# A change to a kernel

A Trainium2 kernel in raw Bass for eight cores. Each change is traced through the code before it is run; then its result is given, and at the end why.

## The inputs

From the reference program:

~~~python
D_MODEL = 1024
BATCH = 8
SEQ = 2048
DEPTH = 2
MEM_LEN = 256
POOL_GROUPS = 4
POOL_GROUP_DIM = D_MODEL // 16
POOL_WIDTH = POOL_GROUPS * POOL_GROUP_DIM
POOL_WINDOWS = (2, 4, 8, 16)
FOX_HEADS = 8
FOX_HEAD_DIM = 64
FOX_WIDTH = FOX_HEADS * FOX_HEAD_DIM
Q_BLOCK = 128
SGU_GROUPS = 4
SGU_GROUP_DIM = D_MODEL // 16
SGU_WIDTH = SGU_GROUPS * SGU_GROUP_DIM
SGU_CHUNK = 128
N_BRANCH = 3
OFF_A = 0
OFF_Q = OFF_A + POOL_WIDTH
OFF_K = OFF_Q + FOX_WIDTH
OFF_V = OFF_K + FOX_WIDTH
OFF_F = OFF_V + FOX_WIDTH
OFF_C = OFF_F + FOX_HEADS
OFF_G = OFF_C + 2 * SGU_WIDTH
N_IN = OFF_G + N_BRANCH * D_MODEL
XATTN_HEADS = 4
XATTN_HEAD_DIM = D_MODEL // XATTN_HEADS
D_FF = 4 * D_MODEL
EPS = 1e-6
NEG = -1e30
kernel_name = "hybrid_pool_fox_sgu_gated_block"
def setup_inputs(seed: int = 0) -> dict:
    key = jax.random.key(seed)
    ks = jax.random.split(key, 24)
    L, D = DEPTH, D_MODEL
    nrm = lambda k, shape, fan_in: jax.random.normal(k, shape, jnp.float32) * (fan_in ** -0.5)
    gain = lambda k, shape: 1.0 + 0.05 * jax.random.normal(k, shape, jnp.float32)
    b_forget = jnp.linspace(1.0, 6.0, FOX_HEADS, dtype=jnp.float32)[None, :] + 0.1 * jax.random.normal(ks[3], (L, FOX_HEADS), jnp.float32)
    return {
        "x": jax.random.normal(ks[0], (BATCH, SEQ, D), jnp.float32),
        "mem": jax.random.normal(ks[1], (BATCH, MEM_LEN, D), jnp.float32),
        "norm_mix_g": gain(ks[2], (L, D)),
        "w_in": nrm(ks[4], (L, D, N_IN), D),
        "b_forget": b_forget,
        "pool_w": nrm(ks[5], (L, POOL_GROUPS, POOL_GROUP_DIM, POOL_GROUP_DIM), POOL_GROUP_DIM),
        "pool_scale": gain(ks[6], (L, POOL_WIDTH)),
        "sgu_norm_g": gain(ks[7], (L, SGU_WIDTH)),
        "sgu_w": nrm(ks[8], (L, SGU_GROUPS, SGU_CHUNK, SGU_CHUNK), SGU_CHUNK),
        "sgu_b": gain(ks[9], (L, SGU_GROUPS, SGU_CHUNK)),
        "w_branch_a": nrm(ks[10], (L, POOL_WIDTH, D), POOL_WIDTH),
        "w_branch_b": nrm(ks[11], (L, FOX_WIDTH, D), FOX_WIDTH),
        "w_branch_c": nrm(ks[12], (L, SGU_WIDTH, D), SGU_WIDTH),
        "b_gate": 0.01 * jax.random.normal(ks[13], (L, N_BRANCH * D), jnp.float32),
        "w_out": nrm(ks[14], (L, D, D), D),
        "norm_xattn_g": gain(ks[15], (L, D)),
        "norm_mem_g": gain(ks[16], (L, D)),
        "w_xq": nrm(ks[17], (L, D, D), D),
        "w_xkv": nrm(ks[18], (L, D, 2 * D), D),
        "w_xo": nrm(ks[19], (L, D, D), D),
        "norm_ffn_g": gain(ks[20], (L, D)),
        "w_ff1": nrm(ks[21], (L, D, D_FF), D),
        "w_ff2": nrm(ks[22], (L, D_FF, D), D_FF),
        "final_norm_g": gain(ks[23], (D,)),
    }
~~~

## The kernel

This version passes the check below. Parts that the changes do not touch are left out, as marked.

~~~python
import numpy as np
from contextlib import ExitStack
import concourse.bass as bass
import concourse.mybir as mybir
from concourse.bass_utils import run_bass_kernel_spmd
F32 = mybir.dt.float32
BF16 = mybir.dt.bfloat16
AF = mybir.ActivationFunctionType
ALU = mybir.AluOpType
D = 1024
S = 2048
DEPTH = 2
MEM = 256
TT = 512
NTT = S // TT
OFF_A, OFF_Q, OFF_K, OFF_V, OFF_F, OFF_C, OFF_G = 0, 256, 768, 1280, 1792, 1800, 2312
N_IN = 5384
EPS = 1e-6
VPL = 61
NV = VPL * DEPTH + 8
C_ID, C_U, C_INV, C_NEG, NCST = 0, 128, 256, 288, 416
NWS = 7
PAGE = 256
NHC = 4
COLUMNS = {"proj": 2048, "f": 2048, "p1": 2048, "gv": 2048, "gu": 2048, "kv": 2048, "p2": 512, "mix": 600, "turn": 560, "nmm": 512, "wo": 4096,
           "mg": 1024, "mh": 1024, "xs": 8192, "xd": 2048, "xo": 4096, "ff1": 4096}
class Sig:
    def __init__(self, name):
        self.name, self.sem, self.n, self.at = name, None, 0, {}
    def up(self, event, by=1):
        self.n += by
        self.at[event] = self.n
        return by
class Eng:
    def __init__(self, h, dry):
        self.h, self.dry, self.past = h, dry, {}
    def wait_ge(self, sig, event):
        if self.dry:
            return
        v = sig.at[event]
        if self.past.get(sig.name, 0) < v:
            self.past[sig.name] = v
            self.h.wait_ge(sig.sem, v)
class Dry:
    def nothing(self, *a, **k):
        return self
# ... lines 47 to 49 left out
    def __init__(self, items, free=None):
        self.items, self.turn, self.got = list(items), 0, {}
        self.free = {} if free is None else free
    def take(self, user, sig, event):
        i = self.items[self.turn % len(self.items)]
        self.turn += 1
        self.got[user] = (i, self.free.get(i))
        self.free[i] = (sig, event)
class Sigs:
    def __init__(self):
        self.every = []
        def s(name):
            self.every.append(Sig(name))
            return self.every[-1]
# ... lines 64 to 71 left out
        self.prob, self.acopy, self.pacopy = s("prob"), s("acopy"), s("pacopy")
        self.half, self.tanh, self.gvcopy, self.vrs = s("half"), s("tanh"), s("gvcopy"), s("vrs")
        self.kvcopy, self.sig, self.gcopy, self.hcopy = s("kvcopy"), s("sig"), s("gcopy"), s("hcopy")
        self.xprob, self.xln, self.xrden, self.relu = s("xprob"), s("xln"), s("xrden"), s("relu")
# ... lines 76 to 81 left out
        self.cube, self.inner, self.gelu, self.gsq = s("cube"), s("inner"), s("gelu"), s("gsq")
        self.wcm, self.vscaled, self.mixb, self.mixed = s("wcm"), s("vscaled"), s("mixb"), s("mixed")
        self.gated, self.added, self.merged = s("gated"), s("added"), s("merged")
        self.x, self.xpn, self.hid = s("x"), s("xpn"), s("hid")
# ... lines 86 to 90 left out
        self.vecs, self.cst, self.wf, self.wbd, self.wsg, self.sgb = s("vecs"), s("cst"), s("wf"), s("wbd"), s("wsg"), s("sgb")
        self.rows = [[s("rows%d_%d" % (hc, t)) for t in range(NTT)] for hc in range(NHC)]
        self.mem = s("mem")
        self.xsave = [s("xsave%d" % t) for t in range(NTT)]
        self.out = s("out")
def build(n_layers=DEPTH):
    nc = bass.Bass("TRN2", target_bir_lowering=False)
    def din(name, shape):
        return nc.dram_tensor(name, list(shape), F32, kind="ExternalInput").ap()
# ... lines 100 to 118 left out
    outT = nc.dram_tensor("outT", [8, 128, S], F32, kind="ExternalOutput").ap()
    xs_t = nc.dram_tensor("xsave", [8, 128, S], F32).ap()
    total = nc.sbuf_top - nc.sbuf_base - 128
    outer = ExitStack()
    outer.enter_context(nc.sbuf_tensor("slab", [128, total], mybir.dt.uint8))
    base0 = nc.sbuf_base - total
    ps = outer.enter_context(nc.psum_tensor("ps", [128, 8, 512], F32))
    names = {}
    top = [(base0 + PAGE - 1) // PAGE * PAGE]
    def at(name, shape, dt, place):
        names[name] = names.get(name, -1) + 1
        return nc.alloc_sbuf_tensor_at("%s%d" % (name, names[name]), list(shape), dt, offset=place)
    def size(shape, dt):
        n = int(np.prod(shape[1:])) * (4 if dt == F32 else 2)
        return (n + PAGE - 1) // PAGE * PAGE
    def new(name, shape, dt):
        place = top[0]
        top[0] += size(shape, dt)
        assert top[0] <= base0 + total, (name, top[0] - base0 - total)
        return at(name, shape, dt, place)
    class Area:
        def __init__(self, start, n):
            self.at, self.end = start, start + n
        def put(self, name, shape, dt):
            place = self.at
            self.at += size(shape, dt)
            assert self.at <= self.end, (name, self.at - self.end)
            return at(name, shape, dt, place)
    XR = top[0]
    top[0] += 65536
    A = new("A", [128, 8, S], BF16)
    MR = top[0]
    top[0] += 32768
    CR = top[0]
    top[0] += 32768
    WS = top[0]
# ... lines 155 to 158 left out
    TB = top[0]
# ... lines 160 to 183 left out
    MT = xa.at
# ... lines 185 to 206 left out
    wsg = at("wsg", [128, 4, 128], F32, mr.at - 2048)
    wcm = mr.put("wcm", [128, 4, 128], BF16)
    bT = mr.put("bT", [128, 2, 128], F32)
    mg = at("mg", [128, 8, S], BF16, MR)
# ... lines 211 to 220 left out
    G = at("G", [128, 8, D], BF16, CR)
    H = at("H", [128, 8, D], BF16, CR + 16384)
# ... lines 223 to 225 left out
    def col(i):
        return vecs[:, i:i + 1]
    def cols(t):
        return slice(t * TT, (t + 1) * TT)
    def at3(a, c):
        return a.rearrange("p (a c) -> p a c", c=c)
# ... lines 232 to 235 left out
        def __init__(self, items, oldest=False):
            self.last = 0
            self.items, self.turn, self.oldest = [i if isinstance(i, tuple) else (i,) for i in items], 0, oldest
# ... lines 239 to 261 left out
    def begin_loads():
        while wanted and slots:
            name = wanted.pop(0)
            w_at[name] = slots.pop(0)
            plan.append(("load", name))
            if name[0] == "qkv" and name[3] == 1 and name[1:3] == (0, 0):
                plan.append(("wf", 0))
            if name[0] == "qkv" and name[3] == 2:
                for which in range(3):
                    plan.append(("load2", name[:3] + (which,)))
    def want(name, pieces, done, after=()):
        w_src[name] = (pieces, after)
        ending[done[0]] = (name, done[1], done[2])
        wanted.append(name)
    def step(*what):
        if what[0] == "free":
            held.discard(what[1])
            return
        plan.append(what)
        if what in ending:
            name, sig, event = ending[what]
            slots.append((w_at[name][0], (sig, event)))
            begin_loads()
    def steps(*whats):
        for what in whats:
            step(*what)
    def cols256(src, q):
        return [(slice(0, 8), slice(0, 256), src[:, q * 256:q * 256 + 256])]
    def norm(n, src, gcol, dst, ready, ring, tw=TT, pair=(), dst_free=()):
        norm_of[n] = (src, gcol, dst, ready, tw, pair, dst_free, 4 if pair else 8)
        ring_of[n] = ring
        Rsr.take(n, s.normed, (n, 7))
    def nsq(n, lo=0, hi=8):
        pair = norm_of[n][5]
        for i in range(lo, hi):
            if pair:
                Tr.take(("nsq", n, i), s.gsum if pair[i // 2] == "pool" else s.dsum, (n, i // 2))
                step("nsq", n, i)
            else:
                Sqr.take((n, i), s.pnorm, (n, i))
                step("nsq", n, i)
    def nadd(n, lo, hi):
        for j in range(lo, hi):
            Sqr.take((n, j), s.pnorm, (n, j))
            step("nadd", n, j)
    def nmm(n, lo=0, hi=None):
        if lo == 0 and n in ring_of:
            take(ring_of[n], ("norm", n), s.rstd, n)
            held.add(bank["norm", n][0])
        for j in range(lo, norm_of[n][7] if hi is None else hi):
            step("nmm", n, j)
    def nend(n):
        step("nrs", n)
        held.discard(bank["norm", n][0])
        ended[bank["norm", n][0]] = len(plan)
        for dc in range(8):
            step("nout", n, dc)
    def sides(n):
        if norm_of[n][5]:
            units = [(3.4, lambda: nsq(n, 0, 2))] + [(3.4, lambda i=i: (nadd(n, i - 1, i), nsq(n, 2 * i, 2 * i + 2))) for i in (1, 2, 3)]
            units += [(3.4, lambda: nadd(n, 3, 4)), (4, lambda: nmm(n, 0, 4))]
        else:
            units = [(1.6, lambda: nsq(n, 0, 2)), (1.6, lambda: nsq(n, 2, 4))]
            units += [(1.6, lambda i=i: (nmm(n, i, i + 1), nsq(n, i + 4, i + 5) if i < 4 else None)) for i in range(8)]
        def mean():
            step("nrs", n)
            held.discard(bank["norm", n][0])
            ended[bank["norm", n][0]] = len(plan)
        return units + [(0, mean)] + [(2 if dc else 6, lambda dc=dc: step("nout", n, dc)) for dc in range(8)]
# ... lines 331 to 344 left out
    def weight(groups):
        return sum(f[0] for f in groups)
    PAIR = ("pool", "dve", "pool", "dve")
    def work(a):
        n = 0
        for st in plan[a:]:
            if st[0] == "score":
                n += 2 * (512 - max(0, st[4] - 4 * st[3]) * 128)
            elif st[0] == "value":
                n += 2 * 72 * (4 - max(0, st[4] - 4 * st[3]))
            elif st[0] == "ff2":
                n += 8 * st[6]
            else:
                n += COLUMNS.get(st[0], 0)
        return n / 1000
    def mix_norm(l, t, ring):
        n = ("mix", l, t)
        if l == 0:
            ready, free = [(s.xin[t][dc], "first") for dc in range(8)], []
        else:
            ready = [(s.x, ("ff2", l - 1, 3, dc, t, 0)) for dc in range(8)]
            free = [(s.ff1, (l - 1, 3, 3, 1, t))]
        norm(n, lambda dc: xt[t][:, dc, :], l * VPL, lambda dc: A[:, dc, cols(t)], ready, ring,
             pair=PAIR if l else (), dst_free=free)
        return n
    def x_norm(what, l, t, ring, pair):
        n = (what, l, t)
        if what == "xat":
            ready, gcol, free = [(s.x, ("wo", l, dc, t)) for dc in range(8)], l * VPL + 36, (s.gate, (l, 7, t, 2))
        else:
            ready, gcol, free = [(s.x, ("xo", l, dc, t)) for dc in range(8)], l * VPL + 52, (s.xscore, (l, t, 3))
        norm(n, lambda dc: xt[t][:, dc, :], gcol, lambda dc: A[:, dc, cols(t)], ready, ring, pair=pair, dst_free=[free])
        return n
    def qkv(l, hc, t, ring, parts="qkv"):
        def one(what):
            e = (l, hc, t)
            take(ring, (what,) + e, {"q": s.qdone, "k": s.kcopy if hc == 0 else s.kdone, "v": s.vdone}[what], e)
            return [[("proj", what, l, hc, t, 0)], [("proj", what, l, hc, t, 1)]], []
        return [(2, lambda what=what: one(what)) for what in parts]
    def forget(l, t):
        def one():
            etr.take((l, t), s.frow, (l, t))
            take(fb, ("f", l, t), s.flog, (l, t))
            return [[("f", l, t, 0)], [("f", l, t, 1), ("flog", l, t)]], [[], [], [("fhi", l, t)], [], [("fmid", l, t)], [], [("flo", l, t), ("rows", l, 0, t)]]
        return [(2, one)]
    def pooling(l):
        def one(fc, t):
            take(fb, ("p1", l, fc, t), s.acopy, (l, fc, t))
            dtr.take((l, fc, t), s.pwbd, (l, fc, t))
            return [[("p1", l, fc, t, 0)], [("p1", l, fc, t, 1)]], [[], [("psum", l, fc, t)], [], [], [("pdiff", l, fc, t)], [], [], [lambda: two(fc, t)]]
        def two(fc, t):
            take(fb, ("p2", l, fc, t), s.pacopy, (l, fc, t))
            step("p2", l, fc, t)
            ended[fb.last] = len(plan)
        return [(2, lambda fc=fc, t=t: one(fc, t)) for fc in range(2) for t in range(NTT)]
    def gelu(e):
        take(fb, e, s.half, e)
        Tr.take(("t1",) + e, s.gelu, e)
        Tr.take(("t2",) + e, s.gelu, e)
    def gate_v(l):
        def one(cp):
            e = ("gv", l, cp)
            gelu(e)
            return [[e + (0,)], [e + (1,), ("half",) + e]], [[("cube",) + e], [], [("tanh",) + e], [("gelu",) + e], [("gvsq", l, cp)]]
        return [(2, lambda cp=cp: one(cp)) for cp in range(8)]
    def gate_u(l):
        def one(fc, t):
            e = ("gu", l, fc, t)
            gelu(e)
            return [[e + (0,)], [e + (1,), ("half",) + e]], [[("cube",) + e], [], [("tanh",) + e], [("gelu",) + e]]
        return [(2, lambda fc=fc, t=t: one(fc, t)) for fc in range(2) for t in range(NTT)]
    def mixes(l):
        def one(fc, t):
            e = ("mix", l, fc, t)
            take(fb, e, s.mixb, e)
            Tr.take(e, s.mixed, e[1:])
            return [[e]], []
        return [(1, lambda fc=fc, t=t: one(fc, t)) for fc in range(2) for t in range(NTT)]
    def kvs(l):
        def one(i):
            take(fb, ("kv", l, i), s.kvcopy, (l, i))
            return [[("kv", l, i, 0)], [("kv", l, i, 1)]], []
        return [(2, lambda i=i: one(i)) for i in range(8)]
    def mem_norm(l, flow):
        n = ("mem", l, 0)
        norm_of[n] = (lambda dc: mT[:, dc, :], l * VPL + 44, lambda dc: hm[:, dc, :], [(s.mem, l)] * 8, MEM, PAIR, [], 4)
        def sums():
            take(fb, ("norm", n), s.rstd, n)
            Rsr.take(n, s.normed, (n, 7))
            nmm(n, 0, 4)
            step("nrs", n)
            ended[fb.last] = len(plan)
        def begin():
            at = flow.beat + 2
            for i in range(4):
                flow.behind.setdefault(at + i, []).append(lambda i=i: (nsq(n, 2 * i, 2 * i + 2), nadd(n, i, i + 1)))
            flow.behind.setdefault(at + 7, []).append(sums)
            for dc in range(8):
                flow.behind.setdefault(at + 10 + dc, []).append(("nout", n, dc))
        return [(0, [begin])]
    def one_step(*what):
        return [(0, [what])]
    def both(a, c):
        out, k = [], 0
        for i, f in enumerate(a):
            while k < len(c) and k * len(a) < i * len(c):
                out.append(c[k])
                k += 1
            out.append(f)
        return out + c[k:]
    class Flow:
        def __init__(self):
            self.beat, self.behind, self.jobs, self.pieces, self.pooled = 0, {}, [], [], 0
            self.given, self.bank = set(), 0
        def add(self, jobs):
            self.jobs += jobs
        def left(self):
            return len(self.pieces) + sum(n for n, _ in self.jobs)
        def piece(self):
            while not self.pieces and self.jobs and not self.jobs[0][0]:
                self.do(self.jobs.pop(0)[1])
            if not self.pieces:
                if not self.jobs:
                    return
                pieces, lags = self.jobs.pop(0)[1]()
                self.bank = fb.last
                self.pieces = [(p, lags if p is pieces[-1] else None) for p in pieces]
            p, lags = self.pieces.pop(0)
            steps(*p)
            self.given.update(p)
            if lags is None:
                return
            ended[self.bank] = len(plan)
            at = self.beat + 1
            if p and p[-1][0] == "p1":
                at = max(at, self.pooled)
                self.pooled = at + 3
            for k, lag in enumerate(lags):
                self.behind.setdefault(at + k, []).extend(lag)
        def next(self):
            self.beat += 1
            self.do(self.behind.pop(self.beat, ()))
        def do(self, whats):
            for what in whats:
                if isinstance(what, tuple):
                    step(*what)
                else:
                    what()
        def finish(self):
            while self.pieces or self.jobs:
                self.piece()
                self.next()
            while self.behind:
                self.next()
    def attention(l, flow, jobs):
        done = 0
        blocks = [(hc, Qi, kj) for hc in range(NHC) for Qi in range(NTT) for kj in range(4 * Qi + 4)]
        per = len(blocks) // NHC
        def cost(b):
            nq = 4 - max(0, b[2] - 4 * b[1])
            return nq * 0.4
        for i in range(len(blocks) + 2):
            if i < len(blocks):
                if i == 0:
                    total = sum(cost(b) for b in blocks) + 2.05 * (flow.left() + sum(n for part in jobs for n, _ in part))
                    pace = total / len(blocks)
                if i % per == 0:
                    flow.add(jobs[i // per])
                    while ("proj", "v", l, i // per, 3, 1) not in flow.given and i:
                        flow.piece()
                hc, Qi, kj = blocks[i]
                take(pairs, ("score", l, hc, Qi, kj), s.prob, (l, hc, Qi, kj))
                pbr.take((l, hc, Qi, kj), s.value, (l, hc, Qi, kj))
                step("score", l, hc, Qi, kj)
                done += cost(blocks[i])
            last = i >= 2 and blocks[i - 2][2] == 4 * blocks[i - 2][1] + 3
            if not last:
                flow.next()
            first = 2 <= i < len(blocks) and blocks[i - 2][2] == 0
            while flow.left() and (i >= len(blocks) or done + 1 < pace * (i + 1) + 1.5 * first):
                flow.piece()
                done += 2.05
                if i >= len(blocks):
                    break
            if i >= 2:
                hc, Qi, kj = blocks[i - 2]
                if kj == 0:
                    take(acc, ("acc", l, hc, Qi), s.tail, (l, hc, Qi))
                step("value", l, hc, Qi, kj)
                if last:
                    onr.take((l, hc, Qi), s.turned, (l, hc, Qi))
                    step("tail", l, hc, Qi)
                    def turn(e=(l, hc, Qi)):
                        take(fb, ("turn",) + e, s.ao, e)
                        step("turn", *e)
                        ended[fb.last] = len(plan)
                    if i <= len(blocks):
                        flow.behind.setdefault(flow.beat + 3, []).append(turn)
                        flow.next()
        flow.finish()
    def loads(l):
        x2 = [(s.xin[0][2], "first")] if l == 0 else []
        x3 = [(s.xin[3][7], "first")] if l == 0 else []
        for pair in range(2):
            for which in range(3):
                e = ("qkv"[which], l, 2 * pair + 1, 3)
                want(("qkv", l, pair, which), [which, pair], (("proj",) + e + (1,), s.pqkv, e), x3 if pair else x2)
            if pair == 0:
                want(("gv", l), cols256(w_in[l, :, OFF_C + 256:], 0), (("gv", l, 7, 1), s.pgate_v, (l, 7)), x3)
        want(("pool", l), cols256(w_in[l, :, OFF_A:], 0), (("p1", l, 1, 3, 1), s.ppool, (l, 1, 3)))
        for i in range(4):
            want(("kv", l, i), cols256(w_xkv[l], i), (("kv", l, i, 1), s.pkv, (l, i)))
        want(("gu", l), cols256(w_in[l, :, OFF_C:], 0), (("gu", l, 1, 3, 1), s.pgate_u, (l, 1, 3)))
        for i in range(4, 8):
            want(("kv", l, i), cols256(w_xkv[l], i), (("kv", l, i, 1), s.pkv, (l, i)))
        for jp in range(4):
            for br in range(3):
                e = (l, 2 * jp + 1, 3, br)
                want(("g", l, jp, br), cols256(w_in[l, :, OFF_G + br * 1024:], jp), (("gate",) + e, s.gate, e))
            c = slice(jp * 256, jp * 256 + 256)
            e = (l, 2 * jp + 1, 3, 2)
            want(("b", l, jp), [(slice(0, 2), slice(0, 256), w_ba[l, :, c]), (slice(2, 6), slice(0, 256), w_bb[l, :, c]),
                                (slice(6, 8), slice(0, 256), w_bc[l, :, c])], (("branch",) + e, s.branch, e))
        for q in range(4):
            e = (l, 3, 2 * q + 1)
            want(("wo", l, q), cols256(w_out[l], q), (("wo",) + e, s.pout, e))
        for hh in range(4):
            e = (l, hh, 3)
            want(("mg", l, hh), [(slice(0, 2), slice(0, 1024), w_xqT[l, hh * 256:hh * 256 + 256, :])], (("mg",) + e, s.pg, e))
        for hh in range(4):
            e = (l, hh, 1, 1)
            want(("mh", l, hh), [(slice(0, 2), slice(0, 1024), w_xo[l, hh * 256:hh * 256 + 256, :])], (("mh",) + e, s.ph, e))
        for fg in range(4):
            for q in range(4 if fg < 3 else 2):
                e = (l, fg, q, 1, 3)
                want(("w1", l, fg, q), cols256(w_ff1[l, :, fg * 1024:], q), (("ff1",) + e, s.ff1, e))
            for q in range(4 if fg < 3 else 0):
                e = (l, fg, 2 * q + 1, 3, 0)
                want(("w2", l, fg, q), cols256(w_ff2[l, fg * 1024:(fg + 1) * 1024], q), (("ff2",) + e + (TT,), s.ff2, e))
        begin_loads()
    def mixer(l):
        flow = Flow()
        def run_with(jobs, units):
            flow.add(jobs)
            count = flow.left()
            def one():
                flow.piece()
                flow.next()
            weave([(2.05, one)] * count, units, 2)
        if l == 0:
            n = mix_norm(0, 0, fb)
            for i in range(8):
                nsq(n, i, i + 1)
                nmm(n, i, i + 1)
            nend(n)
            step("consts")
            run_with(qkv(l, 0, 0, low4) + forget(l, 0), sides(mix_norm(0, 1, fb)))
            step("init", l, 1)
            run_with(qkv(l, 1, 0, low4, "qk") + qkv(l, 0, 1, low4) + qkv(l, 1, 0, low4, "v") + forget(l, 1), sides(mix_norm(0, 2, fb)))
            run_with(qkv(l, 1, 1, low4) + qkv(l, 0, 2, low4) + forget(l, 2), sides(mix_norm(0, 3, fb)))
        else:
            run_with(qkv(l, 0, 0, low4) + forget(l, 0) + qkv(l, 1, 0, low4, "qk") + qkv(l, 0, 1, low4) + forget(l, 1), sides(mix_norm(l, 3, fb)))
            step("init", l, 1)
            run_with(qkv(l, 1, 0, low4, "v") + qkv(l, 1, 1, low4) + qkv(l, 0, 2, low4) + forget(l, 2), [])
        step("mload", l)
        run_with(qkv(l, 1, 2, low4) + qkv(l, 0, 3, low4) + forget(l, 3), [])
        def allqkv(hc, t0=0, t1=NTT):
            return [f for t in range(t0, t1) for f in qkv(l, hc, t, fb)]
        def rows(hc):
            return [f for t in range(NTT) for f in one_step("rows", l, hc, t)]
        more = one_step("wf", l + 1) if l + 1 < n_layers else []
        pool_ = pooling(l)
        jobs = [rows(1) + allqkv(1, 3) + mem_norm(l, flow) + one_step("gvw", l) + one_step("init", l, 2)
                + one_step("poolw", l) + one_step("wcm", l) + both(allqkv(2), pool_[:3] + gate_v(l) + kvs(l)[:4]) + rows(2) + more
                + one_step("vrs", l), [],
                pool_[3:5] + both(allqkv(3), pool_[5:]) + rows(3), both(kvs(l)[4:], gate_u(l) + mixes(l))]
        attention(l, flow, jobs)
        step("xback", l)
        for j in range(8):
            for t in range(NTT):
                for br in range(3):
                    e = (l, j, t, br)
                    take(every8, ("gate",) + e, s.sig, e)
                    Txr.take(("gate",) + e, s.added if br == 1 else s.merged, (l, j, t))
                    step("gate", *e)
                if j == t == 0:
                    take(every8, ("turn", l, 3, 3), s.ao, (l, 3, 3))
                    step("turn", l, 3, 3)
                for br in range(3):
                    e = (l, j, t, br)
                    take(every8, ("branch",) + e, s.gated, e)
                    step("branch", *e)
                step("merge", l, j, t)
    def cross(l):
        def wo(t, ring, lo=0, hi=8):
            for j in range(lo, hi):
                take(ring, ("wo", l, t, j), s.x, ("wo", l, j, t))
                step("wo", l, t, j)
        def mem_g(hh):
            for dp in range(4):
                take(every8, ("mg", l, hh, dp), s.gcopy, (l, hh, dp))
                step("mg", l, hh, dp)
        def mem_h(hh):
            for mc in range(2):
                for n in range(2):
                    take(every8, ("mh", l, hh, mc, n), s.hcopy, (l, hh, mc, n))
                    step("mh", l, hh, mc, n)
        def wos(t, ring):
            return [(4.1, lambda j=j: wo(t, ring, j, j + 1)) for j in range(8)]
        def gs(hh):
            return [(4.2, lambda: mem_g(hh))]
        def hs(hh):
            return [(4.1, lambda: mem_h(hh))]
        wo(0, every8)
        w1, w2 = wos(1, every8), wos(2, every8)
        weave(gs(0) + w1[:2] + gs(1) + w1[2:4] + gs(2) + w1[4:6] + gs(3) + w1[6:], sides(x_norm("xat", l, 0, every8, PAIR)))
        weave(hs(0) + w2[:3] + hs(1) + w2[3:6] + hs(2) + w2[6:] + hs(3), sides(x_norm("xat", l, 1, every8, PAIR)))
        step("xback3", l)
        def xs(t, hh):
            e = (l, t, hh)
            take(pairs, ("xs",) + e, s.xprob, e)
            if t == 0:
                Tr.take(("xs",) + e, s.xout, (l, 0, 7))
                i, free = Tr.got[("xs",) + e]
                xp_at[e] = (pxt[i], free)
            else:
                pxr.take(e, s.xout, (l, t, 7))
                i, free = pxr.got[e]
                xp_at[e] = (pxm[i], free)
            step("xs", *e)
        def xd(t, two):
            take(acc, ("xd", l, t, two), s.xpn, (l, t, 2 * two + 1))
            step("xd", l, t, two)
        def xo(t, lo=0, hi=8):
            for j in range(lo, hi):
                take(xob, ("xo", l, t, j), s.x, ("xo", l, j, t))
                step("xo", l, t, j)
        def xss(t, *hhs):
            return [(8.2, lambda hh=hh: xs(t, hh)) for hh in hhs]
        def xds(t, two):
            return [(2, lambda: xd(t, two))]
        def xos(t, lo=0, hi=8):
            return [(4.1, lambda j=j: xo(t, j, j + 1)) for j in range(lo, hi)]
        def xns(t, hh):
            return [(0, lambda: step("xn", l, t, hh))]
        w3 = wos(3, xob)
        weave(xss(0, 0, 1) + w3[:2] + xds(0, 0) + w3[2:3] + xss(0, 2) + xns(0, 0) + w3[3:4] + xns(0, 1) + w3[4:5] + xss(0, 3) + w3[5:6]
              + xds(0, 1) + w3[6:], sides(x_norm("xat", l, 2, xob, ())))
        for t in range(1, NTT):
            units, k = (sides(x_norm("xat", l, 3, pairs, ())), 2) if t == 1 else (sides(x_norm("ffn", l, t - 2, pairs, PAIR)), 5)
            weave(xss(t, 0) + (xds(t - 1, 1) if t > 1 else []) + xss(t, 1) + xns(t - 1, 2) + xns(t - 1, 3) + xss(t, 2) + xds(t, 0), units[:k])
            xp = xos(t - 1)
            weave(xp[:4] + xns(t, 0) + xp[4:6] + xns(t, 1) + xp[6:], units[k:])
            xs(t, 3)
        xd(3, 1)
    def channel(l):
        last = l + 1 == n_layers
        if not last:
            loads(l + 1)
        def ff1(fg, q, jj, t, ring):
            e = (l, fg, q, jj, t)
            take(ring, ("ff1",) + e, s.relu, e)
            (Tfr if fg == 0 else Tr).take(("ff1",) + e, s.hid, e)
            step("ff1", *e)
        def ff1_tile(fg, t, ring, lo=0, hi=8):
            for k in range(lo, hi):
                ff1(fg, k // 2, k % 2, t, ring)
        def ff2(fg, j, t, c0=0, w=TT):
            take(every8, ("ff2", l, fg, j, t, c0), s.x, ("ff2", l, fg, j, t, c0))
            step("ff2", l, fg, j, t, c0, w)
        def xo(t, lo=0, hi=8):
            for j in range(lo, hi):
                take(xob, ("xo", l, t, j), s.x, ("xo", l, j, t))
                step("xo", l, t, j)
        def ff1s(fg, t, ring, lo=0, hi=8):
            return [(4.1, lambda k=k: ff1(fg, k // 2, k % 2, t, ring)) for k in range(lo, hi)]
        def ff2s(fg, t, c0=0, w=TT):
            return [(8 * w / 1000, lambda j=j: ff2(fg, j, t, c0, w)) for j in range(8)]
        xos = [(4.1, lambda j=j: xo(3, j, j + 1)) for j in range(8)]
        f0 = ff1s(0, 0, low4)
        weave(f0[:2] + [(0, lambda: step("xn", l, 3, 2))] + f0[2:3] + [(0, lambda: step("xn", l, 3, 3))] + f0[3:4] + xos, sides(x_norm("ffn", l, 2, low4, PAIR)))
        weave(f0[4:] + ff1s(0, 1, low7), sides(x_norm("ffn", l, 3, seven, PAIR)))
        ff1_tile(0, 2, low7)
        ff1_tile(0, 3, every8)
        for j in range(8):
            for t in range(NTT):
                ff2(0, j, t)
        tord = [(jj, t) for t in range(NTT - 1) for jj in range(2)] + [(jj, NTT - 1) for jj in range(2)]
        for fg in (1, 2):
            for q in range(4):
                for jj, t in tord:
                    ff1(fg, q, jj, t, every8)
                if fg == 1 and q < 3:
                    steps(("loadc", l, 2 * q), ("loadc", l, 2 * q + 1))
            for j in range(8):
                for t in range(NTT):
                    ff2(fg, j, t)
        def after_norm(t, c0, w):
            if not last:
                return mix_norm(l + 1, t, every8)
            n = ("fin", t, c0)
            part = lambda dc: xt[t][:, dc, c0:c0 + w]
            norm(n, part, VPL * DEPTH, part, [(s.x, ("ff2", l, 3, dc, t, c0)) for dc in range(8)], every8, tw=w, pair=PAIR if w == TT else ())
            return n
        ff1_tile(3, 0, every8)
        for t in range(NTT):
            units = []
            if t >= 1:
                if not last:
                    step("save", l, t - 1)
                units = sides(after_norm(t - 1, 0, TT))
            if t + 1 < NTT or not last:
                weave((ff1s(3, t + 1, every8) if t + 1 < NTT else []) + ff2s(3, t), units)
                if units and last:
                    step("store", t - 1, 0, TT)
            else:
                weave(ff2s(3, t, 0, 256) + ff2s(3, t, 256, 128), units)
                step("store", t - 1, 0, TT)
                weave(ff2s(3, t, 384, 128), sides(after_norm(t, 0, 256)))
                step("store", t, 0, 256)
                for c0 in (256, 384):
                    weave([], sides(after_norm(t, c0, 128)))
                    step("store", t, c0, 128)
        if not last:
            step("save", l, NTT - 1)
    step("init", 0, 0)
    loads(0)
    for l in range(n_layers):
        if l:
            step("init", l, 0)
        mixer(l)
        cross(l)
        channel(l)
    def tensor_program(h, dry):
        e = Eng(h, dry)
        mm = h.matmul
        def freed(user):
            for sig, event in bank[user][1]:
                e.wait_ge(sig, event)
            return bank[user][0]
        def weights(name):
            i = w_at[name][0]
            e.wait_ge(s.w[i], name)
            return i
        for st in plan:
            k = st[0]
            if k == "nmm":
                n, j = st[1:]
                src, gcol, dst, ready, tw, pair, free, kk = norm_of[n]
                b = freed(("norm", n)) if j == 0 else bank["norm", n][0]
                e.wait_ge(s.ones, 0)
                if pair:
                    e.wait_ge(s.gsum if pair[j] == "pool" else s.dsum, (n, j))
                else:
                    e.wait_ge(s.square, (n, j))
                mm(ps[:, b, 0:tw], lhsT=ones_bf[:, :], rhs=sq[Sqr.got[n, j][0]][:, 0:tw], start=j == 0,
                   stop=j == kk - 1).then_inc(s.pnorm.sem, s.pnorm.up((n, j)))
            elif k == "proj":
                what, l, hc, t, half = st[1:]
                name = ("qkv", l, hc // 2, "qkv".index(what))
                i = w_at[name][0]
                e.wait_ge(s.w2nd[i] if hc % 2 else s.w[i], name)
                w = wsq[i]
                b = freed((what, l, hc, t)) if half == 0 else bank[what, l, hc, t][0]
                if what != "v":
                    for dc in range(4 * half, 4 * half + 4):
                        e.wait_ge(s.normed, (("mix", l, t), dc))
                        m = mm(ps[:, b, :], lhsT=w[:, hc % 2, dc, :], rhs=A[:, dc, cols(t)], start=dc == 0, stop=dc == 7)
                else:
                    e.wait_ge(s.normed, (("mix", l, t), 7))
                    for cc in (2 * half, 2 * half + 1):
                        for dc in range(8):
                            m = mm(ps[:, b, cc * 128:(cc + 1) * 128], lhsT=A[:, dc, t * TT + cc * 128:t * TT + cc * 128 + 128],
                                   rhs=w[:, hc % 2, dc, :], start=dc == 0, stop=dc == 7)
                if half == 1:
# ... lines 820 to 829 left out
            elif k == "score":
# ... lines 831 to 835 left out
                e.wait_ge(s.kcopy if hc == 0 else s.kdone, (l, hc, kj // 4))
                e.wait_ge(s.rows[hc][Qi], l)
                e.wait_ge(s.rows[hc][kj // 4], l)
                if diag:
                    e.wait_ge(s.const, 0)
# ... lines 841 to 903 left out
            elif k == "mix":
                l, fc, t = st[1:]
                b = freed(st)
                e.wait_ge(s.wcm, l)
                e.wait_ge(s.vscaled, l)
                for cc in range(4):
                    for gi in range(2):
                        m = mm(ps[gi * 64:gi * 64 + 64, b, cc * 128:cc * 128 + 128],
                               lhsT=gvb[:, t * 4 + cc, (2 * fc + gi) * 64:(2 * fc + gi) * 64 + 64], rhs=wcm[:, 2 * fc + gi, :],
                               start=True, stop=True, tile_position=(0, gi * 64))
                m.then_inc(s.pmix.sem, s.pmix.up((l, fc, t)))
# ... lines 915 to 1021 left out
    def scalar_program(h, dry):
        e = Eng(h, dry)
        act = h.activation
        def freed(got):
            if got[1] is not None:
                e.wait_ge(*got[1])
            return got[0]
        e.wait_ge(s.ones, 0)
        act(out=rstd[0][:, 0:1], in_=ones_bf[:, 0:1], func=AF.Ln, scale=1.0, bias=0.0)
        for st in plan:
# ... lines 1032 to 1116 left out
            elif k == "gvsq":
                l, cp = st[1:]
                e.wait_ge(s.gsq, (l, cp))
                act(out=gvb[:, 2 * cp:2 * cp + 2, :].rearrange("p a c -> p (a c)"), in_=gv[:, :], func=AF.Identity, scale=1.0,
                    bias=0.0).then_inc(s.gvcopy.sem, s.gvcopy.up((l, cp)))
            elif k == "vrs":
                l = st[1]
                e.wait_ge(s.gsq, (l, 7))
                act(out=rs16[:, :], in_=ss[:, :], func=AF.Ln, scale=1.0 / 256, bias=EPS).then_inc(s.vrs.sem, s.vrs.up((l, 0)))
                e.wait_ge(s.vrs, (l, 0))
                act(out=rs16[:, :], in_=rs16[:, :], func=AF.Exp, scale=-0.5, bias=0.0).then_inc(s.vrs.sem, s.vrs.up((l, 1)))
            elif k == "kv" and st[3] == 1:
                l, i, _ = st[1:]
# ... lines 1130 to 1168 left out
    def vector_program(h, dry):
        e = Eng(h, dry)
        tt, stt, ts, copy = h.tensor_tensor, h.scalar_tensor_tensor, h.tensor_scalar, h.tensor_copy
        def freed(got):
            if got[1] is not None:
                e.wait_ge(*got[1])
            return got[0]
# ... lines 1176 to 1182 left out
        for st in plan:
# ... lines 1184 to 1302 left out
            elif k == "gelu":
# ... lines 1304 to 1314 left out
                if u[0] == "gv":
# ... lines 1316 to 1320 left out
                    a.then_inc(s.gsq.sem, s.gsq.up(u[1:]))
            elif k == "vrs":
                l = st[1]
                e.wait_ge(s.gvcopy, (l, 7))
                e.wait_ge(s.vrs, (l, 1))
                for c in range(16):
                    a = ts(out=gvb[:, c, :], in0=gvb[:, c, :], scalar1=rs16[:, c:c + 1], scalar2=None, op0=ALU.mult, op1=ALU.bypass)
                a.then_inc(s.vscaled.sem, s.vscaled.up(l))
            elif k == "wcm":
                l = st[1]
                e.wait_ge(s.wsg, l)
                e.wait_ge(s.const, 0)
                tt(out=wcm[:, :, :], in0=wsg[:, :, :], in1=umat[:, :].unsqueeze(1).broadcast_to([128, 4, 128]),
                   op=ALU.mult).then_inc(s.wcm.sem, s.wcm.up(l))
                e.wait_ge(s.wcm, l)
            elif k == "mix":
                l, fc, t = st[1:]
# ... lines 1338 to 1392 left out
    def gpsimd_program(h, dry):
# ... lines 1394 to 1396 left out
        def alone(sig, event):
            if mine[0] is not None:
                e.wait_ge(*mine[0])
            mine[0] = (sig, event)
        for st in plan:
            k = st[0]
            if k == "init":
                l, i = st[1:]
                if i == 0 and l:
# ... lines 1406 to 1440 left out
            elif k == "wf":
# ... lines 1442 to 1446 left out
                h.dma_start(out=wf1[:, :, :], in_=w_f[l].rearrange("p (kc n) -> p kc n", n=8)).then_inc(s.wf.sem, s.wf.up(l, 16))
            elif k == "poolw":
                l = st[1]
                e.wait_ge(s.const, 0)
# ... lines 1451 to 1471 left out
                def shifted(dst, src, by, keep, i):
                    alone(s.gpool, u + (i,))
                    h.tensor_tensor(out=dst[:, 16 - keep:16 + TT], in0=src[:, 16 - keep:16 + TT], in1=src[:, 16 - keep - by:16 + TT - by],
                                    op=ALU.add).then_inc(s.gpool.sem, s.gpool.up(u + (i,)))
# ... lines 1476 to 1487 left out
    def sync_program(h, dry):
        e = Eng(h, dry)
        dma = h.dma_start
        def first(t):
            for dc in range(8):
                dma(out=xt[t][:, dc, :], in_=xT[dc, :, cols(t)]).then_inc(s.xin[t][dc].sem, s.xin[t][dc].up("first", 16))
# ... lines 1494 to 1502 left out
        def back(l, t):
            for dc in range(8):
                if l:
                    e.wait_ge(s.xsave[t], l - 1)
                dma(out=xt[t][:, dc, :], in_=(xs_t if l else xT)[dc, :, cols(t)]).then_inc(s.xin[t][dc].sem, s.xin[t][dc].up((l, "back"), 16))
        for st in plan:
            k = st[0]
            if k == "rows":
                l, hc, t = st[1:]
                e.wait_ge(s.frow, (l, t))
# ... lines 1513 to 1515 left out
                for hi in range(2):
                    hh = 2 * hc + hi
                    for to, r in ((qT[hc][hi], 64), (kT[hc][hi], 67)):
                        dma(out=to[r:r + 3, cols(t)], in_=P3[hh:hh + 65:32, cols(t)]).then_inc(s.rows[hc][t].sem, s.rows[hc][t].up(l, 16))
            elif k == "gvw":
                l = st[1]
                if l:
# ... lines 1523 to 1562 left out
    with ExitStack() as es:
        for sig in s.every:
            if sig.at:
                sig.sem = es.enter_context(nc.semaphore("s_" + sig.name))
        block = es.enter_context(nc.Block())
        @block.tensor
        def _(h):
            tensor_program(h, False)
        @block.scalar
        def _(h):
            scalar_program(h, False)
        @block.vector
        def _(h):
            vector_program(h, False)
        @block.gpsimd
        def _(h):
            gpsimd_program(h, False)
        @block.sync
        def _(h):
            sync_program(h, False)
# ... lines 1583 to 1601 left out
    def fm(a):
        a = np.asarray(a, np.float32)
        return a.reshape(-1, 128).T
# ... lines 1605 to 1642 left out
def core_inputs(inp, b):
    x = np.asarray(inp["x"], np.float32)[b]
    m = np.asarray(inp["mem"], np.float32)[b]
    return {
        "xT": np.ascontiguousarray(x.T).reshape(8, 128, S),
        "memT": np.ascontiguousarray(m.T).reshape(8, 128, MEM),
    }
_NC_CACHE = {}
# ... lines 1651 to 1666 left out
~~~

## The check

Each version is built for the chip and then run in the instruction-level simulator with its race detector on. The run must end, and the outputs must be finite and agree with the reference within bounds. A version can fail by a data race, a semaphore race, a deadlock, NaN or inf, wrong values, a read of memory that it has not written, or a refusal by the build. The simulator fills memory that was never written with NaN and refuses most reads of bytes that still belong to an earlier tile.

## Change 1, to the kernel above

~~~diff
--- before.py
+++ after.py
@@ -615,8 +615,8 @@
         more = one_step("wf", l + 1) if l + 1 < n_layers else []
         pool_ = pooling(l)
         jobs = [rows(1) + allqkv(1, 3) + mem_norm(l, flow) + one_step("gvw", l) + one_step("init", l, 2)
-                + one_step("poolw", l) + one_step("wcm", l) + both(allqkv(2), pool_[:3] + gate_v(l) + kvs(l)[:4]) + rows(2) + more
-                + one_step("vrs", l), [],
+                + one_step("poolw", l) + both(allqkv(2), pool_[:3] + gate_v(l) + kvs(l)[:4]) + rows(2) + more
+                + one_step("vrs", l) + one_step("wcm", l), [],
                 pool_[3:5] + both(allqkv(3), pool_[5:]) + rows(3), both(kvs(l)[4:], gate_u(l) + mixes(l))]
         attention(l, flow, jobs)
         step("xback", l)
~~~

### Trace

1. One hunk, in `jobs` of `mixer`. `one_step("wcm", l)` leaves its place after `poolw` and before `both(allqkv(2), ... gate_v(l) ...)`. It goes to the end of that first job list, after `one_step("vrs", l)`. The step touches `wsg` (read), `umat` (read), `wcm` (write), and semaphores `wsg`, `const`, `wcm`. Nothing is added or resized, and no bank is touched.

2. Does the plan still reach `mix` with `wcm` made? `tensor_program` for `mix` has `e.wait_ge(s.wcm, l)`, and `mixes(l)` is in the fourth job list. `attention` adds list `i // per` at blocks 0, 40, 80 and 120, and `jobs` in `Flow` is consumed in order. So `wcm` still precedes every `mix` in the plan, and the vector stream meets it earlier. The `wcm` increment has one event per layer, values 1 and 2. No missing event and no changed count.

3. Could the new order deadlock? Vector at `wcm` waits for `s.wsg` at l and `s.const` at 0. Before it, vector at `vrs` waits for `gvcopy` (l,7) and `vrs` (l,1). Scalar produces those from `gsq` (l,7), which comes from `gelu` on vector, earlier. None of these printed waits needs `s.wcm`. The `wsg` load is in a left-out part, so its own waits are not seen. No cycle shows in the printed lines.

4. What bytes does `wsg` own? `wsg = at("wsg", [128, 4, 128], F32, mr.at - 2048)`. It is 4 * 128 * 4 = 2048 bytes per partition, and it ends exactly at the current `mr.at`. The next line, `wcm = mr.put(...)`, starts there, so `wsg` does not overlap `wcm` (1024 bytes) or `bT` (1024 bytes). It was not put into the area: it lies on the last 2048 bytes already handed out by `mr`. So `wsg` is a staging overlay on another buffer, and its lifetime ends where that buffer's begins.

5. Which buffer is it? The puts before it are in left-out lines 185 to 206, so the name is not printed. Two printed facts narrow it. First, `gvsq` copies `gv[:, :]` into `gvb[:, 2 * cp:2 * cp + 2, :]`, which is 2 * 256 = 512 columns. A float32 `gv` would be 512 * 4 = 2048 bytes, exactly the overlay's size; its dtype is not printed. Second, vector's `wcm` branch ends with `e.wait_ge(s.wcm, l)` on its own result, though no printed vector line reads `wcm`. Such a wait makes later vector writes follow the end of the read of `wsg`. The Trainium skill's VectorE page says its DRAIN gap is not a data-visibility fence, so the wait has a purpose if the next vector work writes those bytes.

6. How was the old order protected? The `wsg` load completes, vector waits for `s.wsg`, multiplies and waits for `s.wcm`. Only then come the `gelu` steps of `gate_v` for cp = 0 to 7. Scalar's `gvsq` waits for `gsq` (l, cp), which vector raises after that point. Whether the buffer is `gv` or the tail of `gvb`, its writers followed the read of `wsg`.

7. New order, layer 0. Trip cp = 0: `half`, `cube`, `tanh`, then `gelu` writes the `gv` value, and scalar copies it into `gvb` chunks 0 and 1. No printed wait there names `s.wsg` or `s.wcm`. Trip cp = 3 fills chunks 6 and 7; cp = 7 fills 14 and 15. Then `vrs` rewrites all 16 chunks, and only afterwards does vector wait for `s.wsg`. The load of `wsg` and these writes on the same bytes are thus unordered by every printed line. Even with an early load, `tt(out=wcm..., in0=wsg...)` would read gate values in place of the weights. Layer 1 repeats this.

8. Could the overlaid buffer belong to a later stage, such as `gate_u`? Then the move would be harmless, since `gate_u` comes in the fourth list. The left-out allocation cannot exclude this. The size match and the closing wait point to the `gate_v` buffers.

9. Weighing: counts and progress survive, with step 3 limited by unseen lines. The likely fault is that `gate_v` writes bytes of `wsg` while nothing orders its DMA with them. The race detector would meet that before a comparison finds wrong mixing weights. The forecast is a data race, with wrong values next and a pass only if the hidden buffer is used later.

Verdict before the run: it fails with a data race (chance of passing: 13 in 100).

### Result

The version failed with a data race.

~~~text
RaceCondition: Single-core race (core 0)
WRITE(gv0_131) without proper synchronization with prior op WRITE(wsg0_132) that updates s_wsg to 16, but this WRITE only waited on s_wsg >= 0. The prior op is SDMA packets on HWDGE queue of SP (qSPDynamicHW) engines 0,1,2,3,4,5,6,7,8,9,10,11,12,13,14,15 (#74 on engine 0).
Prior Instruction I-25271 :  SP DMACopy out=[dt.float32@wsg0_132_set:[[512, 128], [1, 512]]] in=[dt.float32@sgu_wT_set:[[512, 128], [1, 512]]] queue=qSPDynamicHW mode=Copy oob_is_err=True cce_op=AluOpType.bypass single_packet=False ant_dge_precooked=True  update:S[s_wsg]+=16
Current Instruction I-20549 : DVE TensorScalarPtr out=[dt.float32@gv0_131_set:[[512, 128], [1, 512]]] in=[dt.float32@T1_66_set:[[512, 128], [1, 512]], 1, dt.float32@T0_65_set:[[512, 128], [1, 512]]] op0=AluOpType.add reverse0=False op1=AluOpType.mult reverse1=False apply_transpose=False is_tensor_scalar_addr=False is_scalar_tensor_tensor=True is_tensor_tensor_scan=False negate_second_output=False  update:S[s_gelu]++1
~~~

## Trying a fix

Step 7 found it: wsg0_132 and gv0_131 share bytes, and the DVE write raising s_gelu waits only for s_wsg >= 0. With `wcm` late, the staging load must also be late: after `gvcopy` (l,7), the last read of `gv`. That load likely sits in `gvw`.

~~~diff
--- before.py
+++ after.py
@@ -615,7 +615,7 @@
         more = one_step("wf", l + 1) if l + 1 < n_layers else []
         pool_ = pooling(l)
-        jobs = [rows(1) + allqkv(1, 3) + mem_norm(l, flow) + one_step("gvw", l) + one_step("init", l, 2)
+        jobs = [rows(1) + allqkv(1, 3) + mem_norm(l, flow) + one_step("init", l, 2)
                 + one_step("poolw", l) + both(allqkv(2), pool_[:3] + gate_v(l) + kvs(l)[:4]) + rows(2) + more
-                + one_step("vrs", l) + one_step("wcm", l), [],
+                + one_step("vrs", l) + one_step("gvw", l) + one_step("wcm", l), [],
                 pool_[3:5] + both(allqkv(3), pool_[5:]) + rows(3), both(kvs(l)[4:], gate_u(l) + mixes(l))]
         attention(l, flow, jobs)
@@ -1520,4 +1520,5 @@
             elif k == "gvw":
                 l = st[1]
+                e.wait_ge(s.gvcopy, (l, 7))
                 if l:
                     e.wait_ge(s.ff2, (l - 1, 3, 7, 3, 0))
~~~

Sync waits for `gvcopy` (l,7), which follows `gsq` (l,7), so all writes and reads of `gv` precede the load; `wcm` then reads fresh weights. No space or count changes. The risk is the hidden body of `gvw`: if it also loads something pooling or `gate_v` needs, the wait deadlocks, and if the load is elsewhere, the race stays. Its name and place make a load for the spatial mixing alone more likely. Chance of passing: 77 in 100.

The patched version passed the check.

The pass confirms that the failing race is gone and that nothing deadlocked; the patched version was not run on a chip. It cures the fault and keeps `wcm` after `vrs`. It gives up the early load of `wsg`, and later sync steps also wait for `gvcopy` (l,7). That `gvw` holds the load was a guess at left-out lines; the pass supports it. The move and the wait were not tested apart.

## Why change 1 failed

Two names on the same bytes need an order from the last use under one name to the first write under the other. In the code, the vector program's only printed wait on the load is `e.wait_ge(s.wsg, l)` in the `wcm` branch, and it covers only vector work placed after it. Before the change that branch stood ahead of `gate_v`, so it protected every `gelu` write of `gv`.

A chip could be harmed too (not run). Here no semaphore orders the SP queue's load of `wsg` with vector's writes of `gv`. If the load lands first, `tt(out=wcm...` reads gate values left by cp = 7 as weights; if it lands among the gate writes, it overwrites `gv`.

The trace in hindsight. Step 7 decided it and holds: "unordered by every printed line". The recounted sizes in step 4 and the blocks 0, 40, 80 and 120 in step 2 hold as well.

Step 5 inferred the overlaid buffer from its size, since the allocation is left out; the message names `gv` and gives it as float32. That settles the choice in step 6 between `gv` and `gvb`, and the doubt in step 8 about `gate_u`. Step 7 also rested on partly left-out `gelu` lines; the message confirms that no wait on the load stands there. The wrong weights of step 7 were not seen in a run.

Step 6 gave the old order: load, product, gate writes. The patched version takes the reverse one: gate writes and copies, load, product. Either keeps the two uses of the bytes apart.

To carry over. When a step that consumes a staging buffer is moved later, find which buffer shares its bytes, and check that the wait on its load still precedes the first write under the other name and that the last read of the staging buffer is known complete before that write, or that the load itself now waits for the last use under that name.
